# A change to a kernel

A Trainium2 kernel in Tile for eight cores. Each change is traced through the code before it is run; then its result is given, and at the end why.

## The inputs

From the reference program:

~~~python
D_MODEL = 1024
BATCH = 1
SEQ = 1024
DEPTH = 1
MIX_WIDTH = D_MODEL
GLA_WIDTH = MIX_WIDTH // 2
POOL_WIDTH = MIX_WIDTH - GLA_WIDTH
GLA_HEADS = 4
GLA_DV = GLA_WIDTH // GLA_HEADS
GLA_DK = GLA_DV // 2
GLA_KEY_WIDTH = GLA_HEADS * GLA_DK
GLA_GATE_RANK = 16
GLA_TAU = 16.0
GLA_CHUNK = 64
POOL_WINDOWS = (2, 4, 8, 16)
POOL_GROUPS = len(POOL_WINDOWS)
POOL_GROUP_WIDTH = POOL_WIDTH // POOL_GROUPS
PEER_HEADS = 8
PEER_NKEYS = 128
PEER_EXPERTS = PEER_NKEYS * PEER_NKEYS
PEER_QDIM = 256
PEER_HALF = PEER_QDIM // 2
PEER_TOPK = 16
PEER_TOKEN_BLOCK = 128
N_MOD = 6
EPS = 1e-6
IN_SIZES = (GLA_KEY_WIDTH, GLA_KEY_WIDTH, GLA_WIDTH, GLA_WIDTH, GLA_GATE_RANK, GLA_GATE_RANK, POOL_WIDTH)
IN_COLS = sum(IN_SIZES)
IN_SPLITS = tuple(int(s) for s in np.cumsum(IN_SIZES)[:-1])
kernel_name = "hybrid_gla_pool_peer_encoder_layer"
_drawn_inputs = setup_float32
def setup_float32(seed: int = 0) -> dict:
    key = jax.random.key(0)
    ks = jax.random.split(key, 24)
    L, D = DEPTH, D_MODEL
    f32 = jnp.float32
    def nrm(k, shape, scale):
        return jax.random.normal(k, shape, f32) * scale
    def gain(k, shape):
        return 1.0 + 0.01 * jax.random.normal(k, shape, f32)
    return {
        "x": jax.random.normal(ks[0], (BATCH, SEQ, D), f32),
        "c": jax.random.normal(ks[1], (BATCH, D), f32),
        "w_mod": nrm(ks[2], (L, D, N_MOD * D), 0.5 * D ** -0.5),
        "b_mod": nrm(ks[3], (L, N_MOD * D), 0.01),
        "g_pre_mix": gain(ks[4], (L, D)),
        "g_post_mix": gain(ks[5], (L, D)),
        "w_in": nrm(ks[6], (L, D, IN_COLS), D ** -0.5),
        "w_alpha_f": nrm(ks[7], (L, GLA_GATE_RANK, GLA_KEY_WIDTH), GLA_GATE_RANK ** -0.5),
        "b_alpha_f": nrm(ks[8], (L, GLA_KEY_WIDTH), 0.01),
        "w_alpha_b": nrm(ks[9], (L, GLA_GATE_RANK, GLA_KEY_WIDTH), GLA_GATE_RANK ** -0.5),
        "b_alpha_b": nrm(ks[10], (L, GLA_KEY_WIDTH), 0.01),
        "g_gla_head": gain(ks[11], (L, GLA_WIDTH)),
        "w_pool": nrm(ks[12], (L, POOL_GROUPS, POOL_GROUP_WIDTH, POOL_GROUP_WIDTH), POOL_GROUP_WIDTH ** -0.5),
        "pool_scale": gain(ks[13], (L, POOL_WIDTH)),
        "w_out": nrm(ks[14], (L, MIX_WIDTH, D), MIX_WIDTH ** -0.5),
        "g_pre_ffn": gain(ks[15], (L, D)),
        "g_post_ffn": gain(ks[16], (L, D)),
        "w_peer_q": nrm(ks[17], (L, D, PEER_HEADS * PEER_QDIM), D ** -0.5),
        "peer_sub_keys": nrm(ks[18], (L, PEER_HEADS, 2, PEER_NKEYS, PEER_HALF), PEER_HALF ** -0.5),
        "peer_u": nrm(ks[19], (L, PEER_EXPERTS, D), D ** -0.5),
        "peer_v": nrm(ks[20], (L, PEER_EXPERTS, D), PEER_HEADS ** -0.5),
    }
def setup_float32(seed=0):
    import zlib
    import numpy as np
    out = dict(_drawn_inputs(seed))
    spreads = {}
    factors = {'g_pre_mix': 2.835,
     'g_post_mix': 3.119,
     'b_alpha_f': 7.443,
     'b_alpha_b': 6.528,
     'g_gla_head': 4.303,
     'pool_scale': 3.539,
     'g_post_ffn': 8.0}
    for name, (base, spread) in spreads.items():
        noise = np.random.default_rng([zlib.crc32(name.encode()), seed]).standard_normal(out[name].shape)
        drawn = base * np.exp(spread * noise) if base else spread * noise
        out[name] = jnp.asarray(drawn.astype(out[name].dtype))
    for name, factor in factors.items():
        out[name] = (out[name] * factor).astype(out[name].dtype)
    return out
def setup_inputs():
    return {k: jnp.asarray(v).astype(jnp.bfloat16) for k, v in setup_float32(0).items()}
~~~

## The kernel

This version passes the check below. Parts that the changes do not touch are left out, as marked.

~~~python
import numpy as np
import concourse.bass as bass
from concourse import mybir
from concourse.kernels.custom_comms.mesh import (
    tile_mesh_allgather_device,
    tile_mesh_alltoall_device,
    tile_mesh_reducescatter_device,
)
A = mybir.AluOpType
AF = mybir.ActivationFunctionType
X = mybir.AxisListType.X
BF = mybir.dt.bfloat16
F32 = mybir.dt.float32
I32 = mybir.dt.int32
RG = [list(range(8))]
EPS = 1e-6
# ... lines 17 to 25 left out
def _bands():
    S = 1024
    out = np.zeros((4, 128, 5, 128), np.float32)
    for g, w in enumerate((2, 4, 8, 16)):
        full = np.zeros((S, S), np.float64)
        for t in range(S):
            lo, hi = max(t - w // 2, 0), min(t + w // 2, S)
            full[lo:hi, t] += 1.0 / (hi - lo)
            full[t, t] -= 1.0
        blk = lambda a, b: full[a * 128:(a + 1) * 128, b * 128:(b + 1) * 128]
        out[g, :, 0] = blk(0, 0)
        out[g, :, 1] = blk(3, 3)
        out[g, :, 2] = blk(7, 7)
        out[g, :, 3] = blk(2, 3)
        out[g, :, 4] = blk(4, 3)
    return out
def _gla_consts():
    j = np.arange(128)[:, None]
    i = np.arange(128)[None, :]
    same = (j // 64) == (i // 64)
    mf = 0.125 * (same & (j <= i)).astype(np.float32)
    mb = 0.125 * (same & (j > i)).astype(np.float32)
    cm = np.ones((128, 1024), np.float32)
    cm[:, ::64] = 0.0
    return np.concatenate([mf, mb, cm], axis=1)
def kernel(tc, ins, outs):
    nc = tc.nc
    V, S_, T, P, SY = nc.vector, nc.scalar, nc.tensor, nc.gpsimd, nc.sync
    out = outs[0]
    ENG = {mybir.EngineType.PE, mybir.EngineType.DVE, mybir.EngineType.Activation}
    def dbg(name, ap):
        if DEBUG:
            d = nc.dram_tensor("dbg_" + name, list(ap.shape), ap.dtype)
            nc.gpsimd.dma_start(out=d[:], in_=ap)
    pid = nc.partition_id()
# ... lines 61 to 66 stand in the diff
        ident = bp.tile([128, 128], F32, name="ident")
        identb = bp.tile([128, 128], BF, name="identb")
        onesf = bp.tile([128, 128], F32, name="onesf")
        UT = bp.tile([128, 8, 16, 128], BF, name="UT")
        vcol = bp.tile([128, 88], F32, name="vcol")
        mv = bp.tile([128, 48], F32, name="mv")
        xo = bp.tile([128, 1024], BF, name="xo")
        gs2 = bp.tile([128, 8], F32, name="gs2")
        gc = bp.tile([128, 16], F32, name="gc")
        h2hi = bp.tile([128, 8, 128], BF, name="h2hi")
# ... lines 77 to 79 left out
        x1 = bp.tile([128, 1024], F32, name="x1")
        G2 = bp.tile([128, 1024], F32, name="G2")
# ... lines 82 to 84 left out
        nh = bp.tile([128, 8], F32, name="nh")
        V.memset(nh[:], -0.5)
        V.memset(onesf[:], 1.0)
        P.affine_select(out=ident[:], in_=onesf[:], pattern=[[-1, 128]], compare_op=A.is_equal,
                        fill=0.0, base=0, channel_multiplier=1)
        V.tensor_copy(identb[:], ident[:])
        P.iota(iot[:], pattern=[[1, 128]], base=0, channel_multiplier=0)
        ps1_cm = tc.psum_pool(name="ps1", bufs=1)
        ps1 = ps1_cm.__enter__()
# ... lines 94 to 114 left out
        def vload(dst, names):
            r0 = 0
            for nm in names:
                n = ins[nm].shape[1] // 128
                SY.dma_start(out=dst[r0:r0 + n, :], in_=ins[nm][0, :].rearrange("(k p) -> k p", p=128))
                r0 += n
        xv = ins["x"][0].rearrange("(q e p) d -> p q e d", e=2, p=128)
        SY.dma_start(out=cT[:], in_=ins["c"][0, :].unsqueeze(1))
        SY.dma_start(out=wm1[:], in_=ins["w_mod"][0][:, 0:2048])
        SY.dma_start(out=xn[0][:], in_=xv[:, 0])
        SY.dma_start(out=Wc[:, :, 320:352], in_=win[:, :, 1536:1568])
        SY.dma_start(out=xn[1][:], in_=xv[:, 1])
        vload(vra, ("g_pre_mix", "b_mod"))
        SY.dma_start(out=wAb[0:16, 0:64], in_=ins["w_alpha_f"][0][:, bass.ds(hd * 64, 64)])
        SY.dma_start(out=wAb[16:32, 64:128], in_=ins["w_alpha_b"][0][:, bass.ds(hd * 64, 64)])
# ... lines 130 to 133 left out
        S_.activation(cth[:], c32[:], AF.Tanh)
        V.scalar_tensor_tensor(c32[:], cth[:], 1.0, c32[:], A.add, A.mult)
        V.tensor_copy(chl[:, 0:1], c32[:])
        V.tensor_tensor(chl[:, 1:2], c32[:], chl[:, 0:1], A.subtract)
# ... lines 138 to 140 left out
        def mod_part(wmt, o, n, dst):
            mps = ps1.tile([128, 512], F32, name="mps", tag="zn", bufs=2)
            for j in range(n):
                T.matmul(mps[:, 2 * j:2 * j + 2], wmt[:, j * 128:(j + 1) * 128], chl[:], start=True, stop=True)
            V.tensor_reduce(modp[:, o:o + n], mps[:, 0:2 * n].rearrange("p (j t) -> p j t", t=2), X, A.add)
            tile_mesh_allgather_device(tc, dst[:], modp[:, o:o + n], "R p f -> S p R f", replica_groups=RG)
        def mod_sum(src, o, n):
            V.tensor_reduce(mv[:, o:o + n], src[:].rearrange("p R f -> p f R"), X, A.add)
            V.tensor_tensor(mv[:, o:o + n], mv[:, o:o + n], vcol[:, 8 + o:8 + o + n], A.add)
# ... lines 150 to 152 left out
        junk = pz.tile([128, 1024], BF, name="junk", tag="jk")
        def x_tile(i, evac=True):
            tp = ps1.tile([128, 1024], BF, name="tp", tag="tp", bufs=2)
            xi = xn[i // 2][:, i % 2, :]
            for k in range(8):
                T.transpose(tp[:, k * 128:(k + 1) * 128], xi[:, k * 128:(k + 1) * 128], identb[:])
            if evac:
                V.tensor_copy(xT[:, :, i * 128:(i + 1) * 128], tp[:].rearrange("p (k t) -> p k t", k=8))
            S_.activation(junk[:], xi, AF.Square, accum_out=ssx[:, i:i + 1])
# ... lines 162 to 164 left out
        wat = ps1.tile([128, 1024], BF, name="wat", tag="tp", bufs=2)
        for k in range(8):
            T.transpose(wat[0:32, k * 128:(k + 1) * 128], Wc[:, k, 320:352], identb[:])
# ... lines 168 to 170 left out
        vps = ps1.tile([128, 1024], BF, name="vps", tag="tp", bufs=2)
        T.transpose(vps[:, 0:56], vra[:], identb[0:56, 0:56])
        V.tensor_copy(vcol[:, 0:56], vps[:, 0:56])
        wup = ps1.tile([128, 8, 128], F32, name="wup", tag="B", bufs=1)
# ... lines 175 to 180 left out
        SY.dma_start(out=xn[2][:], in_=xv[:, 2])
        SY.dma_start(out=xn[3][:], in_=xv[:, 3])
        SY.dma_start(out=Wc[:, :, 0:64], in_=win[:, :, bass.ds(hd * 64, 64)])
        SY.dma_start(out=Wc[:, :, 64:128], in_=win[:, :, bass.ds(hd * 64 + 256, 64)])
        SY.dma_start(out=Wc[:, :, 128:192], in_=win[:, :, bass.ds(pid * 64 + 512, 64)])
        SY.dma_start(out=Wc[:, :, 192:256], in_=win[:, :, bass.ds(pid * 64 + 1024, 64)])
        SY.dma_start(out=Wc[:, :, 256:320], in_=win[:, :, bass.ds(pid * 64 + 1568, 64)])
        SY.dma_start(out=bab[0:64, :], in_=ins["b_alpha_f"][0, bass.ds(hd * 64, 64)].unsqueeze(1))
        SY.dma_start(out=bab[64:128, :], in_=ins["b_alpha_b"][0, bass.ds(hd * 64, 64)].unsqueeze(1))
        SY.dma_start(out=wm2[:], in_=ins["w_mod"][0][:, 2048:6144])
        vload(vrb, ("g_post_mix", "g_pre_ffn", "g_post_ffn", "g_gla_head", "pool_scale"))
        SY.dma_start(out=glac[:], in_=glac_d[:, :])
        SY.dma_start(out=band[:], in_=bands_d[bass.ds(hd, 1), :, :, :].rearrange("o p a b -> (o p) a b"))
        SY.dma_start(out=xo[:], in_=ins["x"][0, bass.ds(pid * 128, 128), :])
# ... lines 195 to 260 left out
        SY.dma_start(out=wpool[:], in_=ins["w_pool"][0].rearrange("g c d -> c g d"))
        SY.dma_start(out=sk[:], in_=ins["peer_sub_keys"][0].rearrange("h s n d -> n (h s) d"))
        for q in range(2):
            SY.dma_start(out=wout[:, 4 * q:4 * q + 4, :],
# ... lines 265 to 267 left out
        def u_units(n, eng=None):
            for _ in range(n):
                if not units:
                    return
                j = units.pop(0)
                tp = ps1.tile([128, 1024], BF, name="tp", tag="tp", bufs=2)
                src = us[j // 2][:, j % 2, :] if j < 16 else sk[:, (j - 16) * 8:(j - 16) * 8 + 8, :].rearrange("p a b -> p (a b)")
                for k in range(8):
                    T.transpose(tp[:, k * 128:(k + 1) * 128], src[:, k * 128:(k + 1) * 128], identb[:])
                dst = UT[:, :, j, :] if j < 16 else skT[:, (j - 16) * 8:(j - 16) * 8 + 8, :]
                turn[0] += 1
                if eng == "A" or (eng is None and turn[0] % 2):
                    S_.activation(dst, tp[:].rearrange("p (k t) -> p k t", k=8), AF.Copy)
                else:
                    V.tensor_copy(dst, tp[:].rearrange("p (k t) -> p k t", k=8))
        zu = ps1.tile([128, 512], F32, name="zu", tag="zn", bufs=2)
        T.matmul(zu[:, 0:1], wA[:], za[:], start=True, stop=True)
        V.scalar_tensor_tensor(nba[:], zu[:, 0:1], -1.0, bab[:], A.mult, A.subtract)
        rbc = pz.tile([128, 1024], F32, name="rbc")
        for hf in range(2):
            rb = ps1.tile([128, 512], F32, name="rb", tag="zn", bufs=2)
            for i in range(4):
                T.matmul(rb[:, i * 128:(i + 1) * 128], rstdN[:, hf * 4 + i:hf * 4 + i + 1].to_broadcast([128, 128]), ident[:],
                         start=True, stop=True)
            S_.activation(rbc[:, hf * 512:(hf + 1) * 512], rb[:], AF.Copy)
        mod_part(wm2, 16, 32, mg2)
        vpb = ps1.tile([128, 1024], BF, name="vpb", tag="tp", bufs=2)
        T.transpose(vpb[:, 0:32], vrb[:], identb[0:32, 0:32])
        sp = pz.tile([128, 1024], F32, name="sp", tag="g1")
        for hf in range(2):
            sl = slice(hf * 512, (hf + 1) * 512)
            V.tensor_tensor(sp[:, sl], u[hf][:], rbc[:, sl], A.mult)
            S_.activation(sp[:, sl], sp[:, sl], AF.Softplus, scale=-1.0, bias=nba[:, 0:1])
        qk = ps1.tile([128, 1024], F32, name="qk", tag="B", bufs=1)
        for hf in range(2):
            for k in range(8):
                for hl in range(2):
                    T.matmul(qk[:, hf * 512:(hf + 1) * 512], W2[:, k, hl, 0:128], xT[:, k, hf * 512:(hf + 1) * 512],
                             start=k + hl == 0, stop=k + hl == 8)
# ... lines 307 to 309 left out
        V.tensor_tensor_scan(Bc[0:64, :], glac[0:64, 256:1280], sp[0:64, :], 0.0, A.mult, A.add)
        V.tensor_tensor_scan(Bc[64:128, ::-1], glac[64:128, 256:1280], sp[64:128, ::-1], 0.0, A.mult, A.add)
        S_.activation(eb[:, 0:1024], Bc[:], AF.Exp, scale=-1.0 / 16)
        S_.activation(enb[:], Bc[:], AF.Exp, scale=1.0 / 16)
        ZB = pz.tile([128, 192], F32, name="ZB")
        zbp = ps1.tile([128, 512], F32, name="zbp", tag="tp", bufs=2)
        for k in range(8):
            for hl in range(2):
                T.matmul(zbp[:, 0:192], shl[:, k, hl:hl + 1].to_broadcast([128, 128]), Wc[:, k, 128:320],
                         start=k + hl == 0, stop=k + hl == 8)
        S_.activation(ZB[:], zbp[:, 0:192], AF.Copy)
        zN = pz.tile([128, 8, 192], F32, name="zN")
        def z_tile(i):
            zn = ps1.tile([128, 512], F32, name="zn", tag="zn", bufs=2)
            for k in range(8):
                for hl in range(2):
                    T.matmul(zn[:, 0:192], xT[:, k, i * 128:(i + 1) * 128], W2[:, k, hl, 128:320],
                             start=k + hl == 0, stop=k + hl == 8)
            if i < 6:
                S_.activation(zN[:, i, :], zn[:, 0:192], AF.Copy, scale=rstdN[:, i:i + 1])
                P.tensor_tensor(zN[:, i, :], zN[:, i, :], ZB[:], A.add)
            else:
                V.scalar_tensor_tensor(zN[:, i, :], zn[:, 0:192], rstdN[:, i:i + 1], ZB[:], A.mult, A.add)
# ... lines 333 to 336 left out
        for dst, o in ((k2, 64), (q2, 0)):
            for hf in range(2):
                sl = slice(hf * 512, (hf + 1) * 512)
                V.tensor_tensor(dst[o:o + 64, sl], qk[o:o + 64, sl], rbc[o:o + 64, sl], A.mult)
        z_tile(0)
        S_.activation(k2[0:64, :], k2[64:128, :], AF.Copy)
        z_tile(1)
        S_.activation(q2[64:128, :], q2[0:64, :], AF.Copy)
# ... lines 345 to 351 left out
        V.scalar_tensor_tensor(k2[:], k2[:], zkd[:, 0:1], enb[:], A.add, A.mult)
        ke = pz.tile([128, 1024], F32, name="ke", tag="g1")
        V.tensor_tensor(ke[:].rearrange("p (n c) -> p n c", c=64), k2[:].rearrange("p (n c) -> p n c", c=64),
                        gam[:].unsqueeze(2).to_broadcast([128, 16, 64]), A.mult)
        V.scalar_tensor_tensor(q2[:], q2[:], zqd[:, 0:1], eb[:, 0:1024], A.add, A.mult)
# ... lines 357 to 360 left out
        V.scalar_tensor_tensor(gs2[:], mv[:, 32:40], 1.0, vcol[:, 64:72], A.add, A.mult)
        keN = pz.tile([128, 8, 128], F32, name="keN", tag="Bc")
        for hf in range(2):
            kp = ps1.tile([128, 512], F32, name="kp", tag="tp", bufs=2)
            for i in range(4):
                T.transpose(kp[:, i * 128:(i + 1) * 128], ke[:, (hf * 4 + i) * 128:(hf * 4 + i + 1) * 128], ident[:])
            S_.activation(keN[:, hf * 4:hf * 4 + 4, :].rearrange("p a b -> p (a b)"), kp[:], AF.Copy, scale=0.125)
        u_units(1, "A")
        z_tile(3)
        bandb = pz.tile([128, 2, 5, 128], BF, name="bandb", tag="Wu")
        pzb = pz.tile([128, 2, 8, 64], BF, name="pzb", tag="waT")
        P.tensor_copy(bandb[:, 0], band[:])
# ... lines 373 to 379 stand in the diff
            sf = ps1.tile([128, 4, 128], F32, name="sf", tag="tp", bufs=2)
            sb = ps1.tile([128, 4, 128], F32, name="sb", tag="tp", bufs=2)
            for i in range(4):
                sl = slice((hf * 4 + i) * 128, (hf * 4 + i + 1) * 128)
                T.matmul(sf[:, i, :], k2[0:64, sl], q2[0:64, sl], start=True, stop=True)
                T.matmul(sb[:, i, :], k2[64:128, sl], q2[64:128, sl], start=True, stop=True)
            hs = slice(hf * 4, hf * 4 + 4)
            V.tensor_tensor(sc[:, hs, :], sf[:], glac[:, None, 0:128].to_broadcast([128, 4, 128]), A.mult)
            V.tensor_tensor(t2[:, hs, :], sb[:], glac[:, None, 128:256].to_broadcast([128, 4, 128]), A.mult)
# ... lines 389 to 395 stand in the diff
        gt = ps1.tile([128, 512], F32, name="gt", tag="tp", bufs=2)
        T.transpose(gt[0:16, 0:128], gc[:], ident[:])
        gct = pz.tile([16, 128], F32, name="gct", tag="jk")
        S_.activation(gct[:], gt[0:16, 0:128], AF.Copy)
        SY.dma_start(out=gdr[:], in_=gct[:])
        SY.dma_start(out=G1[:], in_=gdr[0:8, :].flatten().unsqueeze(0).to_broadcast([128, 1024]))
        SY.dma_start(out=G2[:], in_=gdr[8:16, :].flatten().unsqueeze(0).to_broadcast([128, 1024]))
        u_units(1, "A")
        z_tile(5)
        u2_mm(4)
        u_units(1, "A")
        z_tile(6)
        scores(1)
        u2_mm(5)
        z_tile(7)
# ... lines 411 to 417 stand in the diff
        Sx = pz.tile([128, 1032], F32, name="Sx", tag="g2")
        th = GB[:, 2, 0:512].rearrange("p (a b) -> p a b", a=8)
        osq = GB[:, 2, 512:1024].rearrange("p (a b) -> p a b", a=8)
# ... lines 421 to 427 stand in the diff
        V.tensor_tensor_scan(Sx[64:128, 0:1024][:, ::-1], gzf[64:128, ::-1], Us[64:128, ::-1], 0.0, A.mult, A.add)
        O = ps1.tile([128, 8, 64], F32, name="O", tag="zn", bufs=2)
        for i in range(8):
            T.matmul(O[:, i, :], sc[:, i, :], zN[:, i, 0:64], start=i == 0, stop=False)
            T.matmul(O[:, i, :], t2[:, i, :], zN[:, i, 0:64], start=False, stop=False)
        payP = pz.tile([128, 8, 64], F32, name="payP", tag="jk")
        pp = ps1.tile([128, 8, 64], F32, name="pp", tag="zn", bufs=2)
# ... lines 435 to 447 left out
        S_.activation(payP[:], pp[:], AF.Copy)
        tile_mesh_alltoall_device(tc, rcvP[:], payP[:], replica_groups=RG)
        S_.activation(th, zN[:, :, 64:128], AF.Tanh, scale=0.5)
        V.scalar_tensor_tensor(th, th, 1.0, zN[:, :, 64:128], A.add, A.mult)
# ... lines 452 to 457 left out
        S_.activation(osq, O[:], AF.Square)
        V.scalar_tensor_tensor(payG[:, :, 0:64], O[:], 0.5, th, A.mult, A.mult)
        V.tensor_reduce(payG[:, :, 64], osq, X, A.add)
        tile_mesh_alltoall_device(tc, rcvG[:], payG[:], replica_groups=RG)
        pz_cm.__exit__(None, None, None)
        p2_cm = tc.sbuf_pool(name="p2", bufs=1, reuse_waits="tile")
        p2 = p2_cm.__enter__()
        wq = p2.tile([128, 8, 2048], BF, name="wq")
        us += [p2.tile([128, 2, 1024], BF, name=f"us{n}") for n in range(4, 8)]
        wqv = ins["w_peer_q"][0].rearrange("(k p) n -> p k n", p=128)
        SY.dma_start(out=wq[:, 0:1, :], in_=wqv[:, 0:1, :])
        for j2 in range(4, 8):
            u_load(j2)
        for k in range(1, 8):
            SY.dma_start(out=wq[:, k:k + 1, :], in_=wqv[:, k:k + 1, :])
        mh = p2.tile([128, 8, 128], BF, name="mh")
        ml = p2.tile([128, 8, 128], BF, name="ml")
        ph = p2.tile([128, 4, 128], BF, name="ph")
        pl = p2.tile([128, 4, 128], BF, name="pl")
        junk = p2.tile([128, 1024], BF, name="junk2")
        hp = p2.tile([128, 2, 512], F32, name="hp")
        def split(dst, src, scales):
            for f in range(4):
                if f < 2:
                    S_.activation(hp[:, dst, f * 128:(f + 1) * 128], src[0][:, f, :], AF.Copy,
# ... lines 483 to 488 left out
            V.tensor_tensor(ml[:, dst * 4:dst * 4 + 4, :].rearrange("p a b -> p (a b)"), hp[:, dst, :], d, A.subtract)
        tpl = ps1.tile([128, 4, 128], F32, name="tpl", tag="tp", bufs=2)
        for f in range(4):
            T.transpose(tpl[:, f, :], rcvP[:, 2 * f:2 * f + 2, :].rearrange("p a b -> p (a b)"), ident[:])
        S_.activation(ph[:], tpl[:], AF.Copy)
        V.tensor_tensor(pl[:], tpl[:], ph[:], A.subtract)
        yt = [ps1.tile([128, 2, 128], F32, name="yt", tag="zn", bufs=2) for _ in range(2)]
# ... lines 496 to 500 left out
        u_units(1, "A")
        mx = [ps1.tile([128, 512], F32, name=f"mx{hf}", tag=f"A{hf}", bufs=1) for hf in range(2)]
        def mix(fs, hf, start, stop):
            for hl in range(2):
                for f in fs:
                    T.matmul(mx[hf][:], (mh, ml)[hl][:, f, :], wout[:, f, hf * 512:(hf + 1) * 512],
                             start=start and f == fs[0] and hl == 0, stop=stop and f == fs[-1] and hl == 1)
        mix((4, 5, 6, 7), 0, True, False)
        rsh = p2.tile([128, 4], F32, name="rsh")
        rv = rcvG[:].rearrange("p (h e) f -> p h e f", e=2)
        onN = p2.tile([128, 4, 2, 64], F32, name="onN")
        V.tensor_tensor(rsh[:], rv[:, :, 0, 64], rv[:, :, 1, 64], A.add)
        V.tensor_scalar(rsh[:], rsh[:], 1.0 / 128, EPS, A.mult, A.add)
        P.tensor_tensor(rsh[:], rsh[:], nh[:, 0:4], A.pow)
        V.tensor_tensor(onN[:], rv[:, :, :, 0:64], rsh[:].unsqueeze(2).unsqueeze(3).to_broadcast([128, 4, 2, 64]), A.mult)
        ton = [ps1.tile([128, 2, 128], F32, name="ton", tag="zn", bufs=2) for _ in range(2)]
        for f in range(4):
            T.transpose(ton[f // 2][:, f % 2, :], onN[:, f, :, :].rearrange("p a b -> p (a b)"), ident[:])
# ... lines 519 to 521 left out
        sm = p2.tile([128, 8], F32, name="sm")
        def rstd(dst, a):
            V.tensor_tensor(dst, sm[:, a:a + 1], sm[:, a + 1:a + 2], A.add)
            V.tensor_scalar(dst, dst, 1.0 / 1024, EPS, A.mult, A.add)
            P.tensor_tensor(dst, dst, nh[:, 0:1], A.pow)
        mg = p2.tile([128, 1024], F32, name="mg")
        for hf in range(2):
            sl = slice(hf * 512, (hf + 1) * 512)
            mix((0, 1, 2, 3), hf, False, True)
            S_.activation(junk[:, sl], mx[hf][:], AF.Square, accum_out=sm[:, hf:hf + 1])
            if hf:
                rstd(sm[:, 2:3], 0)
            V.tensor_tensor(mg[:, sl], mx[hf][:], G1[:, sl], A.mult)
        u_units(2, "A")
        for hf in range(2):
            sl = slice(hf * 512, (hf + 1) * 512)
            V.scalar_tensor_tensor(x1[:, sl], mg[:, sl], sm[:, 2:3], xo[:, sl], A.mult, A.add)
            S_.activation(junk[:, sl], x1[:, sl], AF.Square, accum_out=sm[:, 4 + hf:5 + hf])
        u_units(1, "V")
        rstd(sm[:, 6:7], 4)
        u_units(3, "A")
        h2n = p2.tile([128, 1024], F32, name="h2n")
        h2lo = p2.tile([128, 8, 128], BF, name="h2lo")
        h2f = p2.tile([128, 8, 128], F32, name="h2f")
        th2s = []
        for hf in range(2):
            V.tensor_scalar(h2n[:, hf * 512:(hf + 1) * 512], x1[:, hf * 512:(hf + 1) * 512], sm[:, 6:7], None, A.mult)
            th2 = ps1.tile([128, 4, 128], F32, name="th2", tag="zn", bufs=2)
            for i in range(4):
                T.transpose(th2[:, i, :], h2n[:, (hf * 4 + i) * 128:(hf * 4 + i + 1) * 128], ident[:])
            th2s.append(th2)
            for i in range(4):
                k = hf * 4 + i
                if hf == 0:
                    S_.activation(h2hi[:, k, :], th2[:, i, :], AF.Identity, scale=gs2[:, k:k + 1], bias=mv[:, 24 + k:25 + k])
                else:
                    V.tensor_scalar(h2hi[:, k, :], th2[:, i, :], gs2[:, k:k + 1], mv[:, 24 + k:25 + k], A.mult, A.add)
        tile_mesh_allgather_device(tc, h2a[:].rearrange("p k (R t) -> p k R t", R=8), h2hi[:],
                                   "R p k t -> S p k R t", replica_groups=RG)
        for hf in range(2):
            for i in range(4):
                k = hf * 4 + i
                if hf == 0:
                    S_.activation(h2f[:, k, :], th2s[hf][:, i, :], AF.Identity, scale=gs2[:, k:k + 1], bias=mv[:, 24 + k:25 + k])
                else:
                    V.tensor_scalar(h2f[:, k, :], th2s[hf][:, i, :], gs2[:, k:k + 1], mv[:, 24 + k:25 + k], A.mult, A.add)
        del th2s, th2
        V.tensor_tensor(h2lo[:], h2f[:], h2hi[:], A.subtract)
        dbg("x1", x1[:]); dbg("h2hi", h2hi[:]); dbg("h2lo", h2lo[:])
        u_units(2, "A")
# ... lines 572 to 594 stand in the diff
            for m in range(4):
                T.matmul(spn[:, m, :], qh[:, m, :], skT[:, g * 4 + m, :], start=True, stop=False)
                T.matmul(spn[:, m, :], ql[:, m, :], skT[:, g * 4 + m, :], start=False, stop=True)
            V.scalar_tensor_tensor(sP[:, g * 4:g * 4 + 4, :], spn[:].bitcast(I32), -128,
                                   iot[:, None, :].to_broadcast([128, 4, 128]), A.bitwise_and, A.bitwise_or)
            for r in range(g * 4, g * 4 + 4):
                tmp = p2.tile([128, 128], F32, name="tmp", bufs=2)
# ... lines 602 to 611 stand in the diff
        ps1_cm.__exit__(None, None, None)
        man.__exit__(None, None, None)
        with tc.sbuf_pool(name="p3", bufs=1, reuse_waits="tile") as p3, tc.psum_pool(name="ps3", bufs=1, reuse_waits="tile") as ps3, \
                tc.sbuf_pool(name="pv", bufs=1, side="right", reuse_waits="tile") as pv, \
                tc.manual_schedule(engines=ENG):
            Vt = pv.tile([128, 16, 1024], BF, name="Vt")
            vvv = ins["peer_v"][0].rearrange("(j p) d -> p j d", p=128)
            for q in range(8):
                SY.dma_start(out=Vt[:, 2 * q:2 * q + 2, :], in_=vvv[:, 2 * q:2 * q + 2, :])
# ... lines 621 to 625 left out
            def a_blocks(n):
                for _ in range(n):
                    if not ablk:
                        return
                    hf, j = ablk.pop(0)
                    pa_ = ps3.tile([128, 4, 128], F32, name="pa_", tag="pa", bufs=4)
                    for k in range(8):
                        T.matmul(pa_[:].rearrange("p a b -> p (a b)"), UT[:, k, j, :], h2a[:, k, hf * 512:(hf + 1) * 512],
                                 start=k == 0, stop=k == 7)
                    S_.activation(Ag[:, hf * 4:hf * 4 + 4, j, :], pa_[:], AF.Gelu)
            a_blocks(8)
            with tc.sbuf_pool(name="pt", bufs=1, reuse_waits="tile") as pt:
# ... lines 638 to 644 left out
                code = pt.tile([128, 8, 50], F32, name="code")
                for dst, src in ((cand, vv), (code, ixf)):
                    o = 0
                    for a, n in ((0, 16), (1, 8), (2, 5), (3, 4), (4, 3), (5, 2), (6, 2), (7, 2)):
                        V.tensor_tensor(dst[:, :, o:o + n], src[:, :, 1, 0:n],
                                        src[:, :, 0, a:a + 1].to_broadcast([128, 8, n]), A.add)
                        o += n
                    V.tensor_tensor(dst[:, :, 42:50], src[:, :, 0, 8:16], src[:, :, 1, 0:1].to_broadcast([128, 8, 8]), A.add)
# ... lines 653 to 659 left out
                pos = pt.tile([128, 50], F32, name="pos")
                posk = pt.tile([128, 50], F32, name="posk")
                P.iota(pos[:], pattern=[[-1, 50]], base=63, channel_multiplier=0, allow_small_or_imprecise_dtypes=True)
                V.tensor_scalar(posk[:], pos[:], 16384.0, None, A.mult)
                V.tensor_tensor(code[:], code[:], posk[:, None, :].to_broadcast([128, 8, 50]), A.add)
                ex = pt.tile([128, 8, 50], F32, name="ex")
                c1 = pt.tile([128, 8, 1], F32, name="c1")
# ... lines 667 to 673 stand in the diff
                V.tensor_tensor(code[:], code[:], msk[:], A.mult)
                V.scalar_tensor_tensor(ex[:], ex[:], 0.5, pos[:, None, :].to_broadcast([128, 8, 50]), A.mult, A.add)
                V.tensor_tensor(ex[:], ex[:], msk[:], A.mult)
                kx = pt.tile([128, 8, 16], F32, name="kx")
                kg = pt.tile([128, 8, 16], F32, name="kg")
                top16(kx, code[:])
                top16(kg, ex[:])
# ... lines 681 to 691 left out
                V.tensor_tensor(kg[:], kg[:], pf[:], A.subtract)
                zs = pt.tile([128, 8], F32, name="zs")
                V.tensor_reduce(zs[:], kg[:], X, A.add)
                V.reciprocal(zs[:], zs[:])
                V.tensor_tensor(i12[:, 2, :].rearrange("p (a b) -> p a b", b=16), kg[:],
                                zs[:].unsqueeze(2).to_broadcast([128, 8, 16]), A.mult)
                ep = ps3.tile([128, 1024], BF, name="ep", tag="pg", bufs=2)
                for n in range(3):
                    T.transpose(ep[:, n * 128:(n + 1) * 128], i12[:, n, :], identb[:])
                V.tensor_copy(i1T[:], ep[:, 0:128])
# ... lines 702 to 707 stand in the diff
                def c_mul(pn, hf, jh):
                    sel = (slice(None), slice(hf * 4, hf * 4 + 4), slice(jh * 8, jh * 8 + 8))
                    a = Ag[sel + (slice(pn * 32, pn * 32 + 32),)]
                    V.tensor_tensor(a, a, Gr[pn][sel], A.mult)
                with tc.sbuf_pool(name="pg", bufs=1, reuse_waits="tile") as pg:
                    io3 = pg.tile([128, 128, CH], BF, name="io3")
                    P.iota(io3[:], pattern=[[1, 128], [0, CH]], base=0, channel_multiplier=0,
                           allow_small_or_imprecise_dtypes=True)
                    for pn in range(NP):
# ... lines 717 to 719 left out
                        Gs = pg.tile([128, 8, 16, 32], BF, name="Gs", bufs=2)
                        for q in range(32 // CH):
                            t0 = pn * 32 + q * CH
                            bsh = [128, 128, CH]
                            E1 = pg.tile(bsh, BF, name="E1", bufs=2)
                            E2 = pg.tile(bsh, BF, name="E2", bufs=2)
                            V.tensor_tensor(E1[:], io3[:], i1T[:, None, t0:t0 + CH].to_broadcast(bsh), A.is_equal)
                            V.tensor_tensor(E2[:], io3[:], i2T[:, None, t0:t0 + CH].to_broadcast(bsh), A.is_equal)
# ... lines 728 to 734 stand in the diff
                                tt = q * CH + b * 4
                                S_.activation(Gs[:].rearrange("p s j t -> p (s j) t")[:, :, tt:tt + 4],
                                              gq[:].rearrange("p t e -> p e t"), AF.Copy)
                        tile_mesh_alltoall_device(tc, Gr[pn][:].rearrange("p s j t -> p s (j t)"),
                                                  Gs[:].rearrange("p s j t -> p s (j t)"), replica_groups=RG)
                    a_blocks(32)
                for jh in range(2):
                    for pn in range(2):
                        c_mul(pn, 1, jh)
                for pn in (2, 3):
                    for hf in range(2):
                        for jh in range(2):
                            c_mul(pn, hf, jh)
                with tc.sbuf_pool(name="py", bufs=1, reuse_waits="tile") as py:
                    ob = py.tile([128, 1024], BF, name="ob")
# ... lines 750 to 818 stand in the diff
~~~

## The check

Each version is built for the chip and then run in the instruction-level simulator with its race detector on. The run must end, and the outputs must be finite and agree with the reference within bounds. A version can fail by a data race, a semaphore race, a deadlock, NaN or inf, wrong values, a read of memory that it has not written, or a refusal by the build. The simulator fills memory that was never written with NaN and refuses most reads of bytes that still belong to an earlier tile. Tile gives a tile its slot at its first write; tiles of one tag take their slots in the order in which the code first writes them, while other ready work may be reordered; a deadlock over slots is found when the kernel is built. The race detector takes semaphore waits and drains, with what follows from them, as order. Queue order serves between TensorE's matmuls and transposes, except in the row-tile case below; on another engine it does not order a compute instruction's write after an earlier compute instruction's read, whatever the distance. It also counts as data races, when nothing orders them, two engines on one PSUM bank and 32-partition quadrant, reads included; two matmuls from different row tiles of one tiling mode into one bank and quadrant; and two Pool instructions in which different Q7 cores both read or both write the same 16 partitions, the cores being counted from each operand's start partition. A wait on an engine's compute instruction covers its earlier compute instructions. Most reads of SBUF or PSUM bytes last written under another tensor's name are refused, padding included.

## Change 1, to the kernel above

~~~diff
--- before.py
+++ after.py
@@ -61,6 +61,7 @@
     hd = pid // 2
     bands_d = nc.inline_tensor(_bands(), name="bands")
     glac_d = nc.inline_tensor(_gla_consts(), name="glac")
+    idr = nc.inline_tensor(np.tile(np.eye(32, dtype=np.float32), (4, 1)), name="idr")
     with tc.sbuf_pool(name="base", bufs=1) as bp, \
             tc.tile_pool(name="dram", bufs=1, space=bass.MemoryType.DRAM) as dp:
         gdr = dp.tile([16, 128], F32, name="gdr")
@@ -373,7 +374,8 @@
         P.tensor_tensor(bandb[:, 1], band[:], bandb[:, 0], A.subtract)
         z_tile(4)
         Ust = pz.tile([128, 1024], F32, name="Ust", tag="g3")
-        U2 = ps1.tile([128, 2, 8, 64], F32, name="U2", tag="B", bufs=1)
+        U2 = ps1.tile([128, 2, 6, 64], F32, name="U2", tag="B", bufs=1)
+        U2b = ps1.tile([128, 2, 2, 64], F32, name="U2b", tag="A1", bufs=1)
         GS = pz.tile([128, 2, 8, 128], F32, name="GS", tag="wm2")
         sc, t2 = GS[:, 0], GS[:, 1]
         def scores(hf):
@@ -389,7 +391,7 @@
         def u2_mm(i):
             for e in range(2):
                 o = e * 64
-                T.matmul(U2[:, e, i, :], keN[o:o + 64, i, :], zN[o:o + 64, i, 0:64], start=True, stop=True)
+                T.matmul(U2[:, e, i, :] if i < 6 else U2b[:, e, i - 6, :], keN[o:o + 64, i, :], zN[o:o + 64, i, 0:64], start=True, stop=True)
         scores(0)
         for i in range(4):
             u2_mm(i)
@@ -411,7 +413,7 @@
         Us = Ust[:]
         Uv = U2[:].rearrange("p e i v -> p v i e")
         Us4 = Us.rearrange("p (v i e) -> p v i e", i=8, e=2)
-        V.tensor_copy(Us4[:, :, 0:6], Uv[:, :, 0:6])
+        V.tensor_copy(Us4[:, :, 0:6], Uv)
         u2_mm(6)
         u2_mm(7)
         GB = pz.tile([128, 4, 1024], F32, name="GB", tag="xT")
@@ -421,7 +423,7 @@
         gz3 = GB[:, 3, :].rearrange("p (v n) -> p v n", n=16)
         S_.activation(gz3, gz[:, None, :].to_broadcast([128, 64, 16]), AF.Copy)
         gzf = GB[:, 3, :]
-        V.tensor_copy(Us4[:, :, 6:8], Uv[:, :, 6:8])
+        V.tensor_copy(Us4[:, :, 6:8], U2b[:].rearrange("p e i v -> p v i e"))
         S_.activation(pzb[:, 0], zN[:, :, 128:192], AF.Copy)
         P.tensor_tensor(pzb[:, 1], zN[:, :, 128:192], pzb[:, 0], A.subtract)
         V.tensor_tensor_scan(Sx[0:64, 2:1026], gzf[0:64, :], Us[0:64, :], 0.0, A.mult, A.add)
@@ -572,23 +574,6 @@
         sP = p2.tile([128, 16, 128], I32, name="sP")
         sF = sP[:].bitcast(F32)
         qhl = {}
-        def q_mm(g):
-            qp = ps1.tile([128, 4, 128], F32, name="qp", tag="zn", bufs=2)
-            for m in range(4):
-                if g:
-                    u_units(1)
-                for hl, k in [(0, k) for k in range(8)] + ([(1, k) for k in range(8)] if g else []):
-                    T.matmul(qp[:, m, :], wq[:, k, (g * 4 + m) * 128:(g * 4 + m + 1) * 128],
-                             (h2hi, h2lo)[hl][:, k, :], start=k + hl == 0 and (g > 0 or m == 0), stop=k + hl == 8)
-            if not g:
-                for m in range(4):
-                    for k in range(8):
-                        T.matmul(qp[:, m, :], wq[:, k, m * 128:(m + 1) * 128], h2lo[:, k, :], start=False, stop=m + k == 10)
-            qh = p2.tile([128, 4, 128], BF, name="qh", bufs=2)
-            ql = p2.tile([128, 4, 128], BF, name="ql", bufs=2)
-            S_.activation(qh[:], qp[:], AF.Copy)
-            V.tensor_tensor(ql[:], qp[:], qh[:], A.subtract)
-            qhl[g] = (qh, ql)
         def s_mm(g):
             qh, ql = qhl[g]
             spn = ps1.tile([128, 4, 128], F32, name="spn", tag="tp", bufs=2)
@@ -602,10 +587,26 @@
                 V.max(v16[:, r, 0:8], sF[:, r, :])
                 V.match_replace(tmp[:], v16[:, r, 0:8], sF[:, r, :], -3.0e38)
                 V.max(v16[:, r, 8:16], tmp[:])
-        q_mm(0)
-        for g in range(1, 4):
-            q_mm(g)
-            s_mm(g - 1)
+        for g in range(4):
+            qp = ps1.tile([128, 4, 128], F32, name="qp", tag="zn", bufs=2)
+            for m in range(4):
+                for hl, k in [(0, k) for k in range(8)] + ([(1, k) for k in range(8)] if g else []):
+                    T.matmul(qp[:, m, :], wq[:, k, (g * 4 + m) * 128:(g * 4 + m + 1) * 128],
+                             (h2hi, h2lo)[hl][:, k, :], start=k + hl == 0 and (g > 0 or m == 0), stop=k + hl == 8)
+                if g and m == 1:
+                    s_mm(g - 1)
+                elif g and m % 2 == 0:
+                    u_units(1, "A")
+            if not g:
+                for m in range(4):
+                    for k in range(8):
+                        T.matmul(qp[:, m, :], wq[:, k, m * 128:(m + 1) * 128], h2lo[:, k, :], start=False, stop=m + k == 10)
+            qh = p2.tile([128, 4, 128], BF, name="qh", bufs=2)
+            ql = p2.tile([128, 4, 128], BF, name="ql", bufs=2)
+            S_.activation(qh[:], qp[:], AF.Copy)
+            V.tensor_tensor(ql[:], qp[:], qh[:], A.subtract)
+            qhl[g] = (qh, ql)
+        u_units(32, "A")
         s_mm(3)
         p2_cm.__exit__(None, None, None)
         pw_cm.__exit__(None, None, None)
@@ -667,7 +668,7 @@
                 V.tensor_reduce(c1[:], cand[:], X, A.max)
                 V.tensor_tensor(ex[:], cand[:], c1[:].to_broadcast([128, 8, 50]), A.subtract)
                 S_.activation(ex[:], ex[:], AF.Exp)
-                a_blocks(8)
+                a_blocks(9)
                 top16(c8, cand[:])
                 msk = pt.tile([128, 8, 50], F32, name="msk")
                 V.tensor_tensor(msk[:], cand[:], c8[:, :, 15:16].to_broadcast([128, 8, 50]), A.is_ge)
@@ -702,6 +703,7 @@
                 V.tensor_copy(i2T[:], ep[:, 128:256])
                 V.tensor_copy(gT[:], ep[:, 256:384])
             a_blocks(2)
+            half = 0
             NP, CH = 4, 16
             with tc.sbuf_pool(name="pe", bufs=1, reuse_waits="tile") as pe:
                 Gr = [pe.tile([128, 8, 16, 32], BF, name=f"Gr{n}") for n in range(NP)]
@@ -728,7 +730,9 @@
                             V.tensor_tensor(E2[:], E2[:], gT[:, None, t0:t0 + CH].to_broadcast(bsh), A.mult)
                             for b in range(CH // 4):
                                 if b % 2 == 0:
-                                    a_blocks(1)
+                                    if half % 4 != 3 or half == 15:
+                                        a_blocks(1)
+                                    half += 1
                                 gq = ps3.tile([128, 4, 128], F32, name="gq", tag="pg", bufs=2)
                                 for t in range(4):
                                     T.matmul(gq[:, t, :], E2[:, :, b * 4 + t], E1[:, :, b * 4 + t], start=True, stop=True)
@@ -750,69 +754,115 @@
                     sm2 = py.tile([128, 4], F32, name="sm2")
                     jk = py.tile([128, 1024], BF, name="jk")
                     ov = out[0].rearrange("(r p) d -> p r d", p=128)
+                    YT = [py.tile([128, 2048], BF, name=f"YT{n}") for n in range(2)]
+                    r4s = [py.tile([128, 4, 256], F32, name=f"r4{n}") for n in range(2)]
+                    rbs = [py.tile([128, 256], BF, name=f"rb{n}") for n in range(2)]
+                    yg = py.tile([128, 1024], F32, name="yg")
+                    x1t = py.tile([128, 256], F32, name="x1t")
+                    G2t = py.tile([128, 256], F32, name="G2t")
+                    ygt = py.tile([128, 256], F32, name="ygt")
+                    obt = py.tile([128, 256], BF, name="obt")
+                    blk = py.tile([128, 4, 32], F32, name="blk")
+                    for a in range(4):
+                        SY.dma_start(out=x1t[a * 32:a * 32 + 32, :], in_=x1[96:128, a * 256:(a + 1) * 256])
+                        SY.dma_start(out=G2t[a * 32:a * 32 + 32, :],
+                                     in_=gdr[8 + 2 * a:10 + 2 * a, :].flatten().unsqueeze(0).to_broadcast([32, 256]))
+                        SY.dma_start(out=blk[:, a, :], in_=idr[:, :])
                     CHK = ((0, 64), (64, 32), (96, 32))
-                    YT = [py.tile([128, 8, 4, 64], BF, name=f"YT{n}") for n in range(2)]
-                    rY = [py.tile([128, 8, 4, 64], BF, name=f"rY{n}") for n in range(4)]
-                    r4 = py.tile([128, 4, 256], F32, name="r4")
-                    yg = py.tile([128, 1024], F32, name="yg")
-                    def b_piece(c, dq):
+                    G0 = Gr[0][:].rearrange("p s j t -> p (s j t)")
+                    G1_ = Gr[1][:].rearrange("p s j t -> p (s j t)")
+                    PIECE = {(0, 0): (0, 4, G0[:, 0:2048]), (0, 1): (4, 4, G0[:, 2048:4096]),
+                             (1, 0): (0, 4, G1_[:, 0:1024]), (1, 1): (4, 4, G1_[:, 1024:2048]),
+                             (2, 0): (0, 4, G1_[:, 2048:3072]), (2, 1): (4, 2, G1_[:, 3072:3584]),
+                             (2, 2): (6, 2, G1_[:, 3584:4096])}
+                    turnY = [0]
+                    def b_piece(c, q):
                         t0, n = CHK[c]
-                        Y, r = YT[dq][:, :, :, 0:n], rY[c % 2 * 2 + dq][:, :, :, 0:n]
-                        if n < 64:
-                            Y = YT[dq][:].rearrange("p s a t -> p (s a t)")[:, 0:32 * n].rearrange("p (s a t) -> p s a t", s=8, t=n)
-                            r = rY[c % 2 * 2 + dq][:].rearrange("p s a t -> p (s a t)")[:, 0:32 * n].rearrange("p (s a t) -> p s a t", s=8, t=n)
-                        for d4 in range(4):
-                            dt = dq * 4 + d4
+                        d0, nd, r = PIECE[c, q]
+                        Y = YT[turnY[0] % 2][:, 0:8 * nd * n].rearrange("p (s a t) -> p s a t", s=8, t=n)
+                        turnY[0] += 1
+                        for a in range(nd):
+                            dt = d0 + a
                             yp = ps3.tile([128, 512], F32, name="yp", tag="pa", bufs=4)
                             for j in range(16):
                                 T.matmul(yp[:, 0:8 * n], Vt[:, j, dt * 128:(dt + 1) * 128],
                                          Ag[:, :, j, t0:t0 + n], start=j == 0, stop=j == 15)
                             ypv = yp[:, 0:8 * n].rearrange("p (s t) -> p s t", t=n)
-                            if d4 % 2:
-                                S_.activation(Y[:, :, d4, :], ypv, AF.Copy)
+                            if (c, q) == (2, 2) and a == 0:
+                                V.tensor_copy(Y[:, :, a, :], ypv)
                             else:
-                                V.tensor_copy(Y[:, :, d4, :], ypv)
-                        tile_mesh_alltoall_device(tc, r.rearrange("p s a t -> p s (a t)"),
+                                S_.activation(Y[:, :, a, :], ypv, AF.Copy)
+                        tile_mesh_alltoall_device(tc, r.rearrange("p (s f) -> p s f", s=8),
                                                   Y.rearrange("p s a t -> p s (a t)"), replica_groups=RG)
-                        return r
-                    def gather(c, dq, r, y2):
-                        t0, n = CHK[c]
-                        f = r.rearrange("p s a t -> p s (a t)")
-                        w = 4 * n
+                    def tree(c, q):
+                        d0, nd, r = PIECE[c, q]
+                        w = nd * CHK[c][1]
+                        r4, rb = r4s[q % 2], rbs[q % 2]
+                        f = r.rearrange("p (s f) -> p s f", s=8)
                         V.tensor_tensor(r4[:, :, 0:w], f[:, 0:4], f[:, 4:8], A.add)
                         V.tensor_tensor(r4[:, 0:2, 0:w], r4[:, 0:2, 0:w], r4[:, 2:4, 0:w], A.add)
-                        V.tensor_tensor(r4[:, 0, 0:w], r4[:, 0, 0:w], r4[:, 1, 0:w], A.add)
-                        for d4 in range(4):
-                            T.matmul(y2[dq][t0:t0 + n, d4 * 128:(d4 + 1) * 128], r4[:, 0, d4 * n:(d4 + 1) * n], ident[:],
-                                     start=True, stop=True)
-                    def finish(c, y2):
+                        V.tensor_tensor(rb[:, 0:w], r4[:, 0, 0:w], r4[:, 1, 0:w], A.add)
+                    def fold(c, q):
+                        t0, n = CHK[c]
+                        d0, nd, r = PIECE[c, q]
+                        rb = rbs[q % 2]
+                        for a in range(nd):
+                            d = d0 + a
+                            o = y2[q][t0:t0 + n, a * 128:(a + 1) * 128] if c < 2 else \
+                                y3[d // 2 * 32:d // 2 * 32 + 32, d % 2 * 128:d % 2 * 128 + 128]
+                            if (c, q) == (2, 2):
+                                for sr in range(8):
+                                    T.matmul(o, r.rearrange("p (s a t) -> p s a t", s=8, t=n)[:, sr, a, :], identb[:],
+                                             start=sr == 0, stop=sr == 7)
+                            else:
+                                T.matmul(o, rb[:, a * n:(a + 1) * n], identb[:], start=True, stop=True)
+                    def finish(c):
                         t0, n = CHK[c]
                         ts = slice(t0, t0 + n)
                         for dq in range(2):
                             sl = slice(dq * 512, (dq + 1) * 512)
                             S_.activation(jk[ts, sl], y2[dq][ts], AF.Square, accum_out=sm2[ts, dq:dq + 1])
-                        V.tensor_tensor(yg[ts, 0:512], y2[0][ts], G2[ts, 0:512], A.mult)
+                            V.tensor_tensor(yg[ts, sl], y2[dq][ts], G2[ts, sl], A.mult)
                         V.tensor_tensor(sm2[ts, 2:3], sm2[ts, 0:1], sm2[ts, 1:2], A.add)
                         V.tensor_scalar(sm2[ts, 2:3], sm2[ts, 2:3], 1.0 / 1024, EPS, A.mult, A.add)
                         P.tensor_tensor(sm2[ts, 2:3], sm2[ts, 2:3], nh[ts, 0:1], A.pow)
-                        V.tensor_tensor(yg[ts, 512:1024], y2[1][ts], G2[ts, 512:1024], A.mult)
                         oa = bp.tile([128, 8, 1024], BF, name="oa", tag="h2a")
                         V.scalar_tensor_tensor(ob[ts], yg[ts], sm2[ts, 2:3], x1[ts], A.mult, A.add)
                         tile_mesh_allgather_device(tc, oa[ts], ob[ts], "R p f -> S p R f", replica_groups=RG)
                         SY.dma_start(out=ov[ts], in_=oa[ts])
                     y2 = [ps3.tile([128, 512], F32, name=f"y2{dq}", tag=f"y2{dq}", bufs=1) for dq in range(2)]
-                    r00 = b_piece(0, 0)
-                    r01 = b_piece(0, 1)
-                    r10 = b_piece(1, 0)
-                    gather(0, 0, r00, y2)
-                    gather(0, 1, r01, y2)
-                    finish(0, y2)
-                    r11 = b_piece(1, 1)
-                    r20 = b_piece(2, 0)
-                    gather(1, 0, r10, y2)
-                    gather(1, 1, r11, y2)
-                    finish(1, y2)
-                    r21 = b_piece(2, 1)
-                    gather(2, 0, r20, y2)
-                    gather(2, 1, r21, y2)
-                    finish(2, y2)
+                    b_piece(0, 0)
+                    b_piece(0, 1)
+                    b_piece(1, 0)
+                    tree(0, 0)
+                    tree(0, 1)
+                    b_piece(1, 1)
+                    fold(0, 0)
+                    fold(0, 1)
+                    finish(0)
+                    b_piece(2, 0)
+                    tree(1, 0)
+                    tree(1, 1)
+                    fold(1, 0)
+                    fold(1, 1)
+                    finish(1)
+                    y3 = ps3.tile([128, 256], F32, name="y3", tag="pg", bufs=2)
+                    sq = ps3.tile([128, 1], F32, name="sq", tag="y20", bufs=1)
+                    b_piece(2, 1)
+                    tree(2, 0)
+                    b_piece(2, 2)
+                    fold(2, 0)
+                    tree(2, 1)
+                    fold(2, 1)
+                    fold(2, 2)
+                    S_.activation(jk[:, 0:256], y3[:], AF.Square, accum_out=sm2[:, 3:4])
+                    V.tensor_tensor(ygt[:], y3[:], G2t[:], A.mult)
+                    T.matmul(sq[:], blk[:].rearrange("p a b -> p (a b)"), sm2[:, 3:4], start=True, stop=True)
+                    V.tensor_scalar(sm2[:, 2:3], sq[:], 1.0 / 1024, EPS, A.mult, A.add)
+                    P.tensor_tensor(sm2[:, 2:3], sm2[:, 2:3], nh[:, 0:1], A.pow)
+                    V.scalar_tensor_tensor(obt[:], ygt[:], sm2[:, 2:3], x1t[:], A.mult, A.add)
+                    ot = py.tile([128, 8, 256], BF, name="ot")
+                    tile_mesh_allgather_device(tc, ot[:], obt[:], "R p f -> S p R f", replica_groups=RG)
+                    ovt = out[0].rearrange("(r q t) (a d) -> q a t r d", r=8, q=4, a=4)
+                    for a in range(4):
+                        SY.dma_start(out=ovt[3, a], in_=ot[a * 32:a * 32 + 32])
~~~

### Trace

1. Hunks in diff order.
 - `idr`: a new [128,32] inline DRAM tensor.
 - U2 shrinks from [128,2,8,64] to [128,2,6,64], still tag B. `U2b` [128,2,2,64] is new, on tag A1, bufs 1.
 - `u2_mm` writes U2 for i<6 and U2b for i=6,7.
 - The two `Us4` copies read U2 and U2b.
 - `q_mm` is inlined into a loop over g, with fewer `u_units` calls before each `s_mm`, and `u_units(32, "A")` before `s_mm(3)`.
 - `a_blocks(9)` replaces `a_blocks(8)`. A `half` counter thins the later `a_blocks(1)` calls.
 - The tail is rewritten: receive buffers inside Gr[0] and Gr[1], seven pieces, tree/fold, `y3` on tag pg, `sq` on tag y20, and a transposed last chunk with x1t, G2t and blk.

2. `idr` is `np.tile(np.eye(32), (4, 1))`, shape [128,32]. Its only readers are the four DMAs `SY.dma_start(out=blk[:, a, :], in_=idr[:, :])`. Together they fill blk[128,4,32], so blk[p, a*32+t] is 1 where p mod 32 = t. The values suit a sum over the four partition blocks.

3. U2 in bytes per partition. Before, the e stride was 8*64*4 = 2048, so e=0 filled bank 0 of the tag B slot and e=1 filled bank 1. Now the e stride is 6*64*4 = 1536, and the tile ends at 3072. Tag B also holds wup and qk at 4096 bytes, so the slot remains two banks.
 Does any output cross a bank? Slices start at multiples of 256 and are 256 long. 2048 is such a multiple, so none crosses.

4. Which bank does each matmul target? The line is `T.matmul(U2[:, e, i, :] if i < 6 else U2b[:, e, i - 6, :], keN[o:o + 64, i, :], zN[o:o + 64, i, 0:64], start=True, stop=True)` with `o = e * 64`.
 - i=0: e=0 at byte 0, bank 0; e=1 at byte 1536, bank 0.
 - i=1: e=0 at 256, bank 0; e=1 at 1792, bank 0.
 - i=2: e=0 at 512, bank 0; e=1 at 2048, bank 1.
 - i=5: e=0 at 1280, bank 0; e=1 at 2816, bank 1.
 - i=6: U2b, e=0 at 0, e=1 at 512, one bank.
 - i=7: U2b, e=0 at 256, e=1 at 768, the same bank.

5. Do those pairs share a row tile? The operands start at SBUF partition 0 for e=0 and 64 for e=1, with K=64. The Trainium skill says the row tile position follows where lhsT and rhs start, so these are two row tiles of one tiling mode. keN[..., i, :] has 128 columns, so each output spans all 128 partitions and all four quadrants. The pair at i=0 therefore meets in bank 0 in every quadrant, and the pairs at i=6 and i=7 meet in U2b's only bank.

6. Does anything order the e=0 matmul before the e=1 matmul? They are adjacent in the TensorE stream, with no wait on another engine between them for the same i. TensorE queue order covers pairs of its instructions, except two matmuls from different row tiles of one tiling mode into one bank and quadrant. The Trainium skill's PSUM page states that different row tiles cannot access one bank at once and that software must synchronize them; it records error 1004 at four or more fp32 columns, and here there are 64. Tile gives two TensorE instructions queue order only, so it inserts no semaphore. The printed `scores` puts its two row tiles into separate tiles sf and sb, each one bank. Nothing closes this suspicion: it is a PSUM conflict at `u2_mm(0)`.

7. Would the values survive otherwise? Each matmul uses start=True on its own 64 columns with a single pass, so clearing the bank's bits loses no data. The copy `V.tensor_copy(Us4[:, :, 0:6], Uv)` has shape (128,64,6,2) on both sides, and U2b's copy is (128,64,2,2). The fault is one of ordering alone.

8. U2b's slot: tag A1 later holds mx1, and a left-out line presumably gives it to u[1], read by `V.tensor_tensor(sp[:, sl], u[hf][:], ...)` well before. U2b's first write is `u2_mm(6)`, its last reader is the second Us4 copy, and mx1's first write comes later in `mix`. No cycle appears.

9. Inlined loop. g=0 makes qhl[0]. At g=1, m=0 takes one unit, m=1 runs `s_mm(0)`, which reads skT[:, 0:4]. Previously four units preceded it. Is unit 16 popped by then? The initial order of `units` stands in left-out lines, so that point stays open here.
 qp uses tag zn, spn and the units use tp; qp of g−1 is read by qh/ql before the second next qp needs its slot, so there is no cycle.

10. `half` counts 4 panels * 2 q * 2 even b = 16. Trips 3, 7 and 11 skip, leaving 13 blocks. The printed calls sum to 8+9+2+13 = 32, which equals 2*16 blocks, and `a_blocks(32)` sweeps any rest.

11. Tail sizes. G0 has 8*16*32 = 4096 elements: pieces of 8*4*64 = 2048 fill it twice. G1_: 1024 four-row pieces at 0, 1024, 2048, then 512 at 3072 and 3584, ending at 4096. All match `8*nd*n`. Gr is last read by `c_mul`; Tile tracks the overwrite through the same tile.

12. Fold: rb has all 128 partitions as K and starts at partition 0, so one row tile serves each y3 write. Output partitions d//2*32 are 0, 32, 64, 96, M=32. For (2,2), `rbs` is unused and eight accumulating matmuls run consecutively on one column range, with start only at sr=0. Two pieces share no open group in one quadrant: d=6 closes before d=7 opens.
 `sq` waits for finish(2-less) readers of y20: y2[0] is last read in finish(1). y3 covers all 128x256 before the Square reads it: d=0..7 over (2,0), (2,1), (2,2). `V.tensor_tensor(ygt[:], y3[:], G2t[:], A.mult)` has one PSUM input.

13. Last-chunk layout: x1t rows a*32+t hold x1[96+t, a*256:...], matching y3's d//2 block, and gdr rows 8+2a to 10+2a supply 256 values. The output view with q=3 is rows 96..127 of each r. The layout agrees.

14. Weighing. The row-tile conflict in U2 at i=0, and again at i=1, 6 and 7, holds on every schedule, because the two matmuls sit side by side with no semaphore. The open skT question comes later in the run and is only possible. The forecast is that the race detector reports a PSUM bank conflict between two matmuls of `u2_mm`.

Verdict before the run: it fails with a data race (chance of passing: 4 in 100).

### Result

The version failed with a data race.

~~~text
concourse.bass_interp.WorkerRaceCondition: Worker process crashed during simulation: 3 (exit code 1), 5 (exit code 1), 8 (exit code 1)
Worker 3 raised bass_rust.PsumBankConflict: PSUM bank conflict (core 2): PE WRITE(U2_733) and the earlier PE WRITE(U2_733) both use PSUM bank 4, partitions 0-31, and nothing orders them: the earlier instruction is PE instruction #666 and engine PE is only synchronized with PE instructions through #593. PSUM collision: two Tensor Engine matmuls from different row tiles (stationary operands at SBUF partitions 0 and 64, tiling mode 64x128) write the same PSUM bank quadrant (partitions 0-127 and 0-127) without ordering. The PE array runs different row tiles of one tiling mode concurrently; on trn2 [cut]
Prior Instruction I-748 :  PE Matmult wait:S[Pool_88]>=6 out=[dt.float32@U2_733_set:[[768, 128], [1, 64]]] in=[dt.float32@zN_584_set:[[1536, 64], [1, 64]], dt.float32@keN_667_set:[[1024, 64], [1, 128]]] start_tensor_calc=True stop_tensor_calc=True tile_size=(64, 128) tile_position=(0, 0)  layer=timed_kernel
Current Instruction I-749 :  PE Matmult out=[dt.float32@U2_733_set+384:[[768, 128], [1, 64]]] in=[dt.float32@zN_584_set+98304:[[1536, 64], [1, 64]], dt.float32@keN_667_set+65536:[[1024, 64], [1, 128]]] start_tensor_calc=True stop_tensor_calc=True tile_size=(64, 128) tile_position=(64, 0)  layer=timed_kernel
Prior Instruction Traceback:
File "kernel.py", line 397, in kernel
u2_mm(i)
File "kernel.py", line 394, in u2_mm
T.matmul(U2[:, e, i, :] if i < 6 else U2b[:, e, i - 6, :], keN[o:o + 64, i, :], zN[o:o + 64, i, 0:64], start=True, stop=True)
~~~

## Trying a fix

Steps 4 to 6 found this: I-748 and I-749 are `u2_mm(0)` with e=0 and e=1, and +384 elements is byte 1536, still bank 4. Each e needs its own bank, at i=6 and 7 too; `U2b` therefore needs two, and `tp` offers one after `scores(1)`.

~~~diff
--- before.py
+++ after.py
@@ -375,6 +375,5 @@
         z_tile(4)
         Ust = pz.tile([128, 1024], F32, name="Ust", tag="g3")
-        U2 = ps1.tile([128, 2, 6, 64], F32, name="U2", tag="B", bufs=1)
-        U2b = ps1.tile([128, 2, 2, 64], F32, name="U2b", tag="A1", bufs=1)
+        U2 = ps1.tile([128, 2, 8, 64], F32, name="U2", tag="B", bufs=1)
         GS = pz.tile([128, 2, 8, 128], F32, name="GS", tag="wm2")
         sc, t2 = GS[:, 0], GS[:, 1]
@@ -392,5 +391,5 @@
             for e in range(2):
                 o = e * 64
-                T.matmul(U2[:, e, i, :] if i < 6 else U2b[:, e, i - 6, :], keN[o:o + 64, i, :], zN[o:o + 64, i, 0:64], start=True, stop=True)
+                T.matmul(U2[:, e, i, :] if i < 6 else U2b[e][:, i - 6, :], keN[o:o + 64, i, :], zN[o:o + 64, i, 0:64], start=True, stop=True)
         scores(0)
         for i in range(4):
@@ -414,5 +413,7 @@
         Uv = U2[:].rearrange("p e i v -> p v i e")
         Us4 = Us.rearrange("p (v i e) -> p v i e", i=8, e=2)
-        V.tensor_copy(Us4[:, :, 0:6], Uv)
+        V.tensor_copy(Us4[:, :, 0:6], Uv[:, :, 0:6])
+        U2b = [ps1.tile([128, 2, 64], F32, name="U2b0", tag="A1", bufs=1),
+               ps1.tile([128, 2, 64], F32, name="U2b1", tag="tp", bufs=2)]
         u2_mm(6)
         u2_mm(7)
@@ -424,5 +425,6 @@
         S_.activation(gz3, gz[:, None, :].to_broadcast([128, 64, 16]), AF.Copy)
         gzf = GB[:, 3, :]
-        V.tensor_copy(Us4[:, :, 6:8], U2b[:].rearrange("p e i v -> p v i e"))
+        for e in range(2):
+            V.tensor_copy(Us4[:, :, 6:8, e], U2b[e][:].rearrange("p i v -> p v i"))
         S_.activation(pzb[:, 0], zN[:, :, 128:192], AF.Copy)
         P.tensor_tensor(pzb[:, 1], zN[:, :, 128:192], pzb[:, 0], A.subtract)
~~~

The e stride in `U2` is 2048 bytes again, and the `U2b` halves sit in separate banks, so no pair of row tiles meets. No bank is added: `U2b1` waits for `sf` or `sb`, which `scores(1)` has already read, so no slot cycle appears. The remaining risk is a fault hidden behind this one, either `s_mm(0)` reading `skT` before its unit is popped or the rewritten tail. Chance of passing: 66 in 100.

The patched version passed the check.

The run confirms that no two row tiles of one tiling mode now meet unordered in a bank and quadrant; the patched version was not run on a chip. It cures the fault and keeps the first copy on other banks than `u2_mm(6)` and `u2_mm(7)`. It gives up the `U2` that held only the six values of `i` below 6 and the one-tile `U2b`, and `U2b1` takes a turn in `tp`. The `U2b` hunk was not tested alone. Neither hidden fault that the forecast feared appeared.

## Why change 1 failed

The deciding rule is on the Trainium skill's PSUM page: different row tiles may not access one bank at once, and software must order them. Before the change the e step of 8*64*4 = 2048 bytes, one whole bank, kept e=0 and e=1 apart. A chip would be harmed: the page measured error 1004 for such pairs at four or more columns, and these have 64.

The trace in hindsight. The forecast was right, and steps 4 to 6 decided it.

Step 10's count holds: 8+9+2+13 = 32, and the step names the printed `a_blocks(32)` separately, as the sweep. The initial `ablk` list is left out, so that it holds 2*16 blocks is only inferred, from the two values of `hf` and the sixteen of `j` that the printed shapes allow.

Step 8 guessed ("presumably") at u[1] on left-out lines. Step 9 left the skT order open; the message does not reach it, but the patched version keeps the inlined loop and passed, which settles it for the simulator. The same holds for the tail in steps 11 to 13.

The conflict in `U2b` that step 5 found was not reached by the first run; the patched version no longer contains it.

To carry over. When a PSUM tile written by matmuls from different row tiles of one tiling mode is resized, recompute each row tile's byte offset and the 2 KiB bank it falls in; if two share a bank and quadrant, queue order does not protect them.
